# A change to a kernel

A Trainium2 kernel in raw Bass. Each change is traced through the code before it is run; then its result is given, and at the end why.

## The inputs

From the reference program:

~~~python
D_MODEL = 1024
BATCH = 1
SEQ = 256
DEPTH = 1
ATTN_HEAD_DIM = 64
ATTN_HEADS = D_MODEL // ATTN_HEAD_DIM
ATTN_KV_HEADS = ATTN_HEADS // 4
ATTN_GROUP = ATTN_HEADS // ATTN_KV_HEADS
WINDOW = 128
MLSTM_HEADS = 8
MLSTM_V_DIM = D_MODEL // MLSTM_HEADS
MLSTM_QK_DIM = MLSTM_V_DIM // 2
MLSTM_CHUNK = 64
CONV_WIDTH = 4
GATE_SOFTCAP = 15.0
D_FF = ((8 * D_MODEL // 3 + 127) // 128) * 128
FFN_RESIDUAL_WEIGHT = 0.5
NORM_EPS = 1e-6
SZ_AQ = ATTN_HEADS * ATTN_HEAD_DIM
SZ_AK = ATTN_KV_HEADS * ATTN_HEAD_DIM
SZ_AV = ATTN_KV_HEADS * ATTN_HEAD_DIM
SZ_MQ = MLSTM_HEADS * MLSTM_QK_DIM
SZ_MK = MLSTM_HEADS * MLSTM_QK_DIM
SZ_MV = MLSTM_HEADS * MLSTM_V_DIM
SZ_MO = MLSTM_HEADS * MLSTM_V_DIM
SZ_MI = MLSTM_HEADS
SZ_MF = MLSTM_HEADS
SZ_GATES = 2 * D_MODEL
F_OFFSET = SPLIT_POINTS[7]
IN_WIDTH = SPLIT_POINTS[8] + SZ_GATES
MEM_TOKENS = 256
EPS = 1e-6
GLA_HEADS = 4
GLA_DK = 64
GLA_DV = 128
GLA_GATE_RANK = 16
GLA_GATE_NORM = 16.0
GLA_CHUNK = 64
MLA_HEADS = 8
MLA_V = 64
def setup_inputs(seed=0):
    out = dict(first_inputs(seed))
    for name, value in second_inputs(seed + 1).items():
        if name != "x":
            out[name + "_2"] = value
    return out
def setup_inputs(seed=0):
    import zlib
    import numpy as np
    out = dict(_drawn_inputs(seed))
    spreads = {}
    factors = {'attn_sinks': 7.427,
     'mlstm_head_norm': 2.941,
     'norm_mix_2': 3.087,
     'gla_gate_b_2': 2.87,
     'gla_out_norm_2': 7.546,
     'mla_q_a_norm_2': 8.0,
     'mla_kv_a_norm_2': 8.0,
     'mla_q_norm_2': 8.0,
     'mla_k_norm_2': 8.0,
     'norm_xa_2': 8.0,
     'norm_mem_2': 8.0,
     'xa_q_norm_2': 8.0,
     'xa_k_norm_2': 8.0,
     'norm_ffn_2': 13.47,
     'ffn_conv_b_2': 18.749}
    for name, (base, spread) in spreads.items():
        noise = np.random.default_rng([zlib.crc32(name.encode()), seed]).standard_normal(out[name].shape)
        drawn = base * np.exp(spread * noise) if base else spread * noise
        out[name] = __import__('jax').numpy.asarray(drawn.astype(out[name].dtype))
    for name, factor in factors.items():
        out[name] = (out[name] * factor).astype(out[name].dtype)
    return out
~~~

## The kernel

This version passes the check below. Parts that the changes do not touch are left out, as marked.

~~~python
import numpy as np
import concourse.bass as bass
from concourse import mybir
from contextlib import ExitStack
P = 128
T = 256
TB = T // P
D = 1024
DC = D // P
FF = 2816
FC = FF // P
FP = FC // 2
SLAB = 11 * 256
VEC_LOADS, SMALL_LOADS = 27, 11
GW = 256 + 16
# ... lines 16 to 22 left out
V_FFN1, V_MIX, V_FFN2, V_FINAL, V_MIX2, V_XA, V_MEM, V_FFN3 = 0, 8, 16, 24, 32, 40, 48, 56
# ... lines 24 to 35 left out
def first_numbers():
    slab, acc, s, n = {}, {}, 0, 0
# ... lines 38 to 76 left out
WIDE = ("n3", "n8")
# ... lines 78 to 94 left out
def build(nc, A, consts, out):
    f32, f32r, i32 = mybir.dt.float32, mybir.dt.float32r, mybir.dt.int32
    ALU, ACT = mybir.AluOpType, mybir.ActivationFunctionType
    MUL, ADD, SUB, MAX, MIN = ALU.mult, ALU.add, ALU.subtract, ALU.max, ALU.min
    SLAB0, ACC0, SLABS = first_numbers()
    ctx = ExitStack()
    with ctx:
        def sb(name, shape, dt=f32, scope=ctx):
            return scope.enter_context(nc.sbuf_tensor(name, shape, dt))
        sems = {}
        def S(name):
            name = SHARED.get(name, (name, 0))[0]
            if name not in sems:
                sems[name] = ctx.enter_context(nc.semaphore("s_" + name))
            return sems[name]
        def signal(name, count):
# ... lines 111 to 118 stand in the diff
        sq = sb("sq", [P, 4, 512])
        cst = sb("cst", [P, C_ALL])
        vec = sb("vec", [P, 256])
        std = sb("std", [P, 512])
        rstd = sb("rstd", [P, 512])
        bav = sb("bav", [P, 256])
        with ExitStack() as sc:
            bmv = sb("bmv", [P, 1024], scope=sc)
        with ExitStack() as sc:
            xkt = sb("xkt", [P, 2, 512], scope=sc)
        with ExitStack() as sc:
            stt_ = sb("stt_", [P, 3, 2, P], scope=sc)
# ... lines 131 to 188 left out
        with ExitStack() as sc:
            xraw = sb("xraw", [P, TB, D], scope=sc)
        with ExitStack() as sc:
            sigo = sb("sigo", [P, 8, T], scope=sc)
            gate = sb("gate", [P, 16, T], scope=sc)
# ... lines 194 to 216 left out
                mgs = sb("mgs", [P, 512], scope=s2)
            with ExitStack() as s2:
                ch = sb("ch", [P, DC, T], f32r, scope=s2)
                cl = sb("cl", [P, DC, T], f32r, scope=s2)
# ... lines 221 to 228 stand in the diff
                gpad = sb("gpad", [P, 2, T + 2], scope=s2)
                gcv = sb("gcv", [P, 512], scope=s2)
                vraw = sb("vraw", [P, 2, P], scope=s2)
            with ExitStack() as s2:
                memraw = sb("memraw", [P, TB, D], scope=s2)
        with ExitStack() as sc:
# ... lines 235 to 239 left out
            prob2 = sb("prob2", [P, 2, 4, T], scope=sc)
            probT2 = sb("probT2", [P, 2, 512], scope=sc)
            ketok = sb("ketok", [P, TB, 256], scope=sc)
            sog = sb("sog", [P, TB, 512], scope=sc)
            xkf = sb("xkf", [P, 4, T], scope=sc)
# ... lines 245 to 253 left out
                att = sb("att", [P, 2, 512], scope=s1)
                dec = sb("dec", [P, 8], scope=s1)
            with ExitStack() as s1:
                mh = sb("mh", [P, DC, T], f32r, scope=s1)
                ml = sb("ml", [P, DC, T], f32r, scope=s1)
# ... lines 259 to 266 stand in the diff
        def col(n, lo=0, hi=P):
            return vec[lo:hi, n:n + 1]
        def pairs(t, j):
            return t[:, 2 * j:2 * j + 2, :].rearrange("p c t -> p (c t)")
        def rpair(t, j):
            return t[:, :, :].rearrange("p c t -> p (c t)")[:, bass.ds(j * 512, 512)]
        def f(ap):
            return ap.bitcast(f32)
# ... lines 275 to 277 left out
        X_BANKS = (Q[1], Q[2], Q[3], Q[5])
# ... lines 279 to 285 left out
        xtok = ytok
# ... lines 287 to 300 left out
        def lo_ready(eng, s, i, half):
            eng.wait_ge(*signal("w_lo", 2 * s + half + 1 + 4 * i))
        def slab_used(eng, s, i=0, half=1):
            eng.wait_ge(*signal("w_used", 2 * s + half + 1 + 4 * i))
        def acc_freed(eng, n, i=0):
            eng.wait_ge(*signal(f"acc_free{n % 2}", n // 2 + 1 + i))
        def free_sem(n):
            return S(f"acc_free{n % 2}")
        def halves(nk):
            return (0, (nk + 1) // 2), ((nk + 1) // 2, nk)
# ... lines 311 to 322 left out
        VALUES = SLAB0["wkv"] + 1
# ... lines 324 to 340 left out
        def split_hi(act, s, i=0, only=None):
# ... lines 342 to 346 left out
            slot = s % 2
# ... lines 348 to 355 left out
            for half, (a, b) in enumerate(halves(nk)):
# ... lines 357 to 362 left out
                nc.scalar.activation(wh[:, slot, a * nw:b * nw], raw[:, slot, a * nw:b * nw],
                                     ACT.Copy).then_inc(S("w_hi"), 1)
        def split_lo(dve, s, i=0, only=None):
            if s >= SLABS:
                return
            slot = s % 2
# ... lines 369 to 375 left out
            for half, (a, b) in enumerate(halves(nk)):
                if only is not None and half != only:
                    continue
                dve.wait_ge(*signal("w_hi", 2 * s + half + 1 + 4 * i))
                nc.vector.tensor_tensor(wl[:, slot, a * nw:b * nw], raw[:, slot, a * nw:b * nw],
                                        f(wh[:, slot, a * nw:b * nw]), SUB).then_inc(S("w_lo"), 1)
        block = ctx.enter_context(nc.Block())
        @block.sync
        def _(sp):
# ... lines 385 to 454 left out
            def feed_forward(up, down, gate_w, up_w, down_w):
# ... lines 456 to 458 left out
                if s0 == 0:
                    for half in range(2):
                        sp.dma_start(raw[:, 1, half * 1024:(half + 1) * 1024].rearrange("p (k c) -> p k c", k=4),
                                     u[:, 4 * half:4 * half + 4, 0:256]).then_inc(S("raw1" if half else "raw_second"), 16)
# ... lines 463 to 483 left out
            wide = raw[:, VALUES % 2, 0:8 * GW].rearrange("p (k c) -> p k c", k=8)
            sp.dma_start(wide[:, :, 0:256], win[:, :, I_AV:I_AV + 256]).then_inc(S(f"raw{VALUES % 2}"), 16)
            sp.dma_start(wide[:, :, 256:GW], win[:, :, I_MI:I_MI + 16]).then_inc(S("gates_in"), 16)
# ... lines 487 to 500 left out
            sp.dma_start(memraw[:, :, :], A["mem_2"][0].rearrange("(b p) c -> p b c", p=P)).then_inc(S("mem_in"), 16)
# ... lines 502 to 519 left out
            for q in range(3):
                c = slice(q * 256, (q + 1) * 256)
                acc_freed(sp, ACC0["f3d"] + q)
                sp.dma_start(rows_out[:, :, c], xtok[:, :, c]).then_inc(S("stored"), 16)
            for b in range(TB):
                sp.wait_ge(*signal("res", b + 1))
                sp.dma_start(rows_out[:, b, 768:D], xtok[:, b, 768:D]).then_inc(S("stored"), 16)
            sp.wait_ge(*signal("stored", 16 * 5))
        @block.tensor
        def _(pe):
            mm = nc.tensor.matmul
# ... lines 531 to 561 left out
            def norm_everywhere(st):
                pe.wait_ge(*signal(st + "_hs", 1))
                mm(Q[0][:, 0:T], ones, sq[:, 0, 0:T], start=True, stop=True).then_inc(S(st + "_ss"), 1)
            def norm_spread(st):
                pe.wait_ge(*signal(st + "_rc", 1))
                last = 4 if st == "n5" else 2
# ... lines 568 to 587 left out
            def product(s, i, nk, n, xh, xl, k0=0, first=True, last=True, tokens=False,
                        before=None, width=P, part=None, used=(1, 1), nw=256, c0=0, narrow=None, high=None, own=False):
                o, slot = L[n % 2], s % 2
                for half, (ka, kb) in enumerate(halves(nk)):
                    if part is not None and half != part:
                        continue
                    if before is not first_slab:
                        lo_ready(pe, s, i, half)
                    sweeps = ((0, 1, 2),) if high is None else ((0, 2), (1,))
                    for sweep, k in [(sweep, k) for sweep in sweeps for k in range(ka, kb)]:
                        if sweep == (0, 2):
                            high(k)
                        elif before is not None:
                            before(k)
                        if own and k == 0:
                            mm(o[0:32, 0:T], wh[:, slot, c0:c0 + 32], xh[:, k0, :], start=True, stop=True, skip_group_check=True)
                        if narrow is not None and narrow[0] == k:
                            mm(narrow[1][0:32, 0:T], wh[:, slot, k * nw + c0:k * nw + c0 + 32], xh[:, k0 + k, :],
                               start=True, stop=True, skip_group_check=True)
                        for m in range(2):
                            rows = P if m == 0 else width
                            dst = o[0:rows, m * T:(m + 1) * T]
                            st = first and k == 0 and m == 0 and sweep[0] == 0
                            en_ = last and k == nk - 1 and m == 1 and sweep == sweeps[-1]
                            if tokens:
                                c = slice(k * 256, (k + 1) * 256)
                                t = slice(m * P, (m + 1) * P)
                                xa, xb = xh[:, k0 + k, t], xl[:, k0 + k, t]
                                three = ((xa, wh[:, slot, c]), (xb, wh[:, slot, c]), (xa, wl[:, slot, c]))
                            else:
                                c = slice(k * nw + c0 + m * P, k * nw + c0 + m * P + rows)
                                xa, xb = xh[:, k0 + k, :], xl[:, k0 + k, :]
                                three = ((wh[:, slot, c], xa), (wh[:, slot, c], xb), (wl[:, slot, c], xa))
                            for q in sweep:
                                a, b = three[q]
# ... lines 623 to 628 stand in the diff
                product(s, 0, 8, n, xh, xl, before=first_slab if st == "n1" else normed_input(st),
                        high=high_input(st) if st == "n8" else None)
                if st == "n1":
                    product(s + 1, 0, 8, n + 1, xh, xl, before=lambda k: k == 4 and norm_spread(st))
                    return
                if st in WIDE:
                    open_acc(n + 1)
                    product(s + 1, 0, 8, n + 1, xh, xl, before=lambda k: k == 1 and (st == "n8" and rows_of_x(), norm_everywhere(st)))
# ... lines 637 to 639 left out
                if extra is not None:
                    product(s + 1, 0, 8, n + 1, xh, xl, before=lambda k: (late(st)(k), extra(k)))
                else:
                    product(s + 1, 0, 8, n + 1, xh, xl, before=late(st))
            def by_pairs(name, st, xh, xl):
                s, n = SLAB0[name], ACC0[name]
                for k in range(4):
                    open_acc(n + k)
# ... lines 648 to 654 stand in the diff
                        lo_ready(pe, s + r, 0, half)
                        order = [(k, m) for k in range(ka, kb) for m in range(2)]
                        if r + half == 2:
                            order = [(k, m) for m in range(2) for k in range(ka, kb)]
                        for k, m in order:
                            c, t = slice(k * 256, (k + 1) * 256), slice(m * P, (m + 1) * P)
                            xa, xb = hh[:, 11 * r + k, t], hl[:, 11 * r + k, t]
                            for q, (a, b) in enumerate(((xa, wh[:, slot, c]), (xb, wh[:, slot, c]), (xa, wl[:, slot, c]))):
                                ins = mm(banks[m][:, 0:T], a, b, start=r + k + q == 0, stop=r == 1 and k == 10 and q == 2,
                                         skip_group_check=True)
                            if r == 1 and (k, m) == (10, 0):
                                ins.then_inc(S("first_rows"), 1)
                        ins.then_inc(S("w_used"), 1)
            def feed_forward(up, down, st, between=None, tokens=False):
                s, n = SLAB0[up], ACC0[up]
                opening(up, st, ah, al)
                for r in range(2):
                    pe.wait_ge(free_sem(n + r), (n + r - 2) // 2 + 2)
                    product(s + r, 1, 8, n + r, ah, al, narrow=(2, Q[5 if st == "n8" else 4]) if r == 0 else None)
                with pe.Fori(2, FP) as i:
                    for r in range(2):
                        pe.wait_ge(free_sem(n + r), (n + r - 2) // 2 + 1 + i)
                        product(s + r, i, 8, n + r, ah, al)
                s, n = SLAB0[down], ACC0[down]
                for q in range(4):
                    open_acc(n + q)
                    if tokens and q == 3:
                        last_columns(s + 6, n + 3)
                        break
# ... lines 684 to 691 stand in the diff
                def do_scores(u):
                    if u >= 1:
                        pe.wait_ge(*signal(st + "_mx", 4 * u))
                    for hh_ in range(4):
                        q, k = scores(u, hh_)
                        w = k.shape[1]
                        ins = mm(Q[hh_ % 2][:, (hh_ // 2) * 256:(hh_ // 2) * 256 + w], q, k,
                                 start=True, stop=True, skip_group_check=True)
# ... lines 700 to 709 left out
                def do_outputs(u):
# ... lines 711 to 714 left out
                    for lo, hi, o0, hs in outputs:
                        for b in range(units[u]):
# ... lines 717 to 719 left out
                            ins = mm(bank[lo:hi, o0:o0 + P * len(hs)], v, x, start=b == 0 and o0 == 0,
                                     stop=b == units[u] - 1, skip_group_check=True)
                    ins.then_inc(S(st + "_pv"), 1)
                return do_scores, do_transposes, do_outputs
            def turning(n):
                for _ in range(n):
                    mm(Q[0][:, 0:P], stmp[:, 0, 0:P], stmp[:, 0, 0:P], start=True, stop=True, skip_group_check=True)
# ... lines 727 to 731 left out
            def transpose_in(src, st, banks, pieces=range(4)):
                for j in pieces:
                    for c in range(2):
                        for b in range(TB):
                            o = (c * TB + b) * P
                            k = 2 * j + c
                            ins = nc.tensor.transpose(banks[j][:, o:o + P], src[:, b, k * P:(k + 1) * P], ident)
                    ins.then_inc(S(st), 1)
# ... lines 740 to 762 left out
            banks, slot = (L[(n + 1) % 2], Q[5]), VALUES % 2
            for half, (ka, kb) in enumerate(halves(8)):
# ... lines 765 to 772 left out
                ins.then_inc(S("w_used"), 1)
# ... lines 774 to 815 left out
            def m_numerators(g):
# ... lines 817 to 819 left out
                for n, h in enumerate(M_HEADS[g]):
                    first, second = numer(g, 0)[:, n, :], numer(g, 1)[:, n, :]
# ... lines 822 to 825 left out
            def mlstm_hooks(m):
# ... lines 827 to 829 left out
                return {0: lambda k: k == 3 and gate_rows(),
# ... lines 831 to 833 left out
                        19: lambda k: (k == 2 and m_numerators(1), k == 5 and m_numerators(2))}.get(m)
            s, n = SLAB0["wmqk"], ACC0["wmqk"]
            pe.wait_ge(*signal("keys", 1))
            for m in range(MIX):
# ... lines 838 to 847 left out
                product(s + m, 0, 8, n + m, ah, al, tokens=4 <= m < 8, before=mlstm_hooks(m))
            def attention_projection(k):
                open_acc(ACC0["pa"] + k)
                product(SLAB0["pa"] + k, 0, 8, ACC0["pa"] + k, eh, el, before=normed_input("at") if k == 0 else None, own=k in (0, 2))
# ... lines 852 to 861 left out
            m_transposes()
            attention_projection(2)
            attention_projection(3)
            by_pairs("pm", "mo", bh, bl)
            by_pairs("wo", "mg", ch, cl)
# ... lines 867 to 873 stand in the diff
                for b in range(TB):
                    mm(Q[1][:, b:b + 1], sq[:, 2, b * P:(b + 1) * P], ones[:, 0:1], start=b == 0, stop=True,
                       skip_group_check=True)
                pe.wait_ge(*signal("kpe", 1))
                for b in range(TB):
# ... lines 879 to 881 left out
            def query_sums():
                pe.wait_ge(*signal("kv_rd", 1))
                acc_freed(pe, ACC0["w2"] + 1)
                for c in range(2):
                    for b in range(TB):
                        ins = mm(Q[1][:, 2 + b:3 + b], sq[:, 3, c * T + b * P:c * T + (b + 1) * P], ones[:, 0:1],
                                 start=c + b == 0, stop=c == 1, skip_group_check=True)
                ins.then_inc(S("qs_ps"), 1)
            def gate_logits():
                acc_freed(pe, ACC0["w2"])
                for c in range(2):
                    ins = mm(Q[0][:, c * T:(c + 1) * T], w2g[0:16, c * P:(c + 1) * P], alr,
                             start=c == 0, stop=True, skip_group_check=True)
# ... lines 895 to 903 left out
            product(s, 0, 8, n, ah, al, before=normed_input("n5"), high=high_input("n5"), width=64)
            open_acc(n + 1)
            product(s + 1, 0, 8, n + 1, ah, al, before=latent_hook)
# ... lines 907 to 909 left out
            pe.wait_ge(*signal("mem_lo", 4))
            lo_ready(pe, s, 0, 1)
            for j in range(4):
# ... lines 913 to 918 left out
                else:
                    ins.then_inc(S("w_used"), 2)
# ... lines 921 to 924 left out
            for j in range(4):
# ... lines 926 to 936 left out
                else:
                    ins.then_inc(S("w_used"), 2)
# ... lines 939 to 1146 left out
        def _(act):
# ... lines 1148 to 1180 left out
            def stage_loop(name, nslabs, evac, st=None):
                s, n = SLAB0[name], ACC0[name]
                def body(i, last):
                    for r in range(2):
                        if last and r == 1:
# ... lines 1186 to 1188 left out
                        if st is not None and isinstance(i, int) and i == 0 and r == 1:
                            norm_root(st)
                        if evac is not None:
                            slab_used(act, s + r, i)
                            evac(i, r)
                looped(act, nslabs // 2, body, peel=st is not None and nslabs > 2)
            def feed_forward(up, down, st, conv=False, part=None, between=None):
                s, n = SLAB0[up], ACC0[up]
                def body(i, last):
                    if last:
# ... lines 1199 to 1201 left out
                    if isinstance(i, int) and i == 0 and st != "n1":
# ... lines 1203 to 1208 left out
                        A_(sil[:, :], sil[:, :], ACT.Silu).then_inc(S(up + "_si"), 1)
                    if last:
                        split_hi(act, s + 2 * i + 3)
                    else:
# ... lines 1213 to 1218 stand in the diff
                s = SLAB0[down]
                for q in range(4):
                    if q > 0:
                        split_hi(act, s + 2 * q + 1)
                        if part is not None:
                            part(q - 1)
                    if between is not None:
                        between(q)
                    split_hi(act, s + 2 * q + 2)
                if st == "n3":
                    split_hi(act, s + 9, only=0)
                if part is not None:
                    part(3)
            def attention(st, units, prob, probT, sinks=False):
                def exps(u):
                    for h in range(4):
                        act.wait_ge(*signal(st + "_mx", 4 * u + h + 1))
                        w = units[u] * P
                        A_(prob[:, u % 2, h, 0:w], prob[:, u % 2, h, 0:w], ACT.Exp, bias=rmx[:, u % 2, h:h + 1],
                           scale=-1.0, accum_out=rsm[:, u % 2, h:h + 1]).then_inc(S(st + "_ex"), 1)
# ... lines 1239 to 1241 left out
                def transposed(u):
# ... lines 1243 to 1245 left out
                    for b in range(units[u]):
                        ins = A_(probT[:, b, :], Q[2 + b][:, :], ACT.Copy)
# ... lines 1248 to 1250 left out
            def first_load(ka, kb, sem):
                act.dma_start(raw[:, 0, ka * 256:kb * 256].rearrange("p (k c) -> p k c", k=kb - ka),
                              gate1[:, ka:kb, 0:256]).then_inc(S(sem), 16)
            def first_split(ka, kb, sem):
                A_(wh[:, 0, ka * 256:kb * 256], raw[:, 0, ka * 256:kb * 256], ACT.Copy).then_inc(S(sem), 1)
# ... lines 1256 to 1264 left out
            def first_hi(j):
                act.wait_ge(*signal("x_ps", j + 1))
                for c in range(2):
                    ins = A_(ah[:, 2 * j + c, :], X_BANKS[j][:, c * T:(c + 1) * T], ACT.Copy, scale=col(V_FFN1 + 2 * j + c))
# ... lines 1269 to 1280 left out
            A_(wh[:, 1, 0:1024], raw[:, 1, 0:1024], ACT.Copy).then_inc(S("w_hi"), 1)
            split_hi(act, 1, only=1)
            for b in range(TB):
                if b:
                    act.wait_ge(*signal("x_sq", b))
                A_(stmp[:, :, :].rearrange("p a t -> p (a t)"), xraw[:, b, :], ACT.Square, scale=1.0 / 32,
                   accum_out=vv[:, b:b + 1]).then_inc(S("x_sq"), 1)
            act.wait_ge(*signal("x_sq", 2))
            act.wait_ge(*signal("roots", 1))
            act.wait_ge(*signal("first_eps", 1))
            A_(root[:, 0:2], vv[:, 0:2], ACT.Sqrt, bias=vv[:, 2:3]).then_inc(S("n1_sd"), 1)
# ... lines 1292 to 1300 stand in the diff
                for half in range(2):
                    c = slice(16 * half, 16 * half + 16)
                    A_(cosT[:, :, c], quarter[:, :, :], ACT.Sin)
                    ins = A_(sinT[:, :, c], ang[:, :, :], ACT.Sin, scale=1.0 if half else -1.0)
                ins.then_inc(S("sines"), 1)
# ... lines 1306 to 1308 left out
            feed_forward("f1u", "f1d", "n1", between=copies_and_sines, part=lambda j: norm_part("n2", V_MIX, with_gains, j))
            stage_loop("wq", 4, None, st="n2")
            stage_loop("wkv", 2, None)
            def sigmoid(m):
                name, v, dst, k = ("wmo", V_BMO, sigo, m - 8) if m < 12 else ("wg", V_BG, gate, m - 12)
                acc_freed(act, ACC0[name] + k)
                for half in range(2):
                    c = 2 * k + half
                    ins = A_(dst[:, c, :], stmp[:, k % 2, half * T:(half + 1) * T], ACT.Sigmoid, bias=col(v + c))
                ins.then_inc(S("sig"), 1)
            def m_weights(g):
                act.wait_ge(*signal("m_D", g + 1))
                v = w0[:, 4 * g:4 * g + 4, :]
                A_(v, v, ACT.Exp, scale=-1.0)
                v = w1[:, 4 * g:4 * g + 4, :]
                A_(v, v, ACT.Exp, scale=-1.0).then_inc(S("m_w"), 1)
# ... lines 1325 to 1332 left out
            for m in range(MIX):
# ... lines 1334 to 1343 left out
                if m == 1:
# ... lines 1345 to 1347 left out
                    A_(ti[:, T:512], Q[5][0:8, T:512], ACT.Tanh, bias=bif[:, 3:4], scale=1.0 / 15).then_inc(S("if_use"), 1)
                    act.wait_ge(*signal("if_use", 1))
                    A_(lse[:, :], ti[:, T:512], ACT.Exp, scale=-15.0).then_inc(S("m_e"), 1)
# ... lines 1351 to 1360 left out
                elif m == 17:
                    act.wait_ge(*signal("at_yo", 8))
                    for j in range(4):
                        A_(pairs(eh, j), pairs(aq, j), ACT.Copy).then_inc(S("at_hi"), 1)
# ... lines 1365 to 1372 left out
            A_(ssm[:, :, :], ssm[:, :, :], ACT.Sqrt, scale=1.0 / P).then_inc(S("m_sd"), 1)
            split_hi(act, s + 2)
            split_hi(act, s + 3)
            for j in range(4):
                act.wait_ge(*signal("mo_y", j + 1))
                A_(pairs(bh, j), pairs(xn, j), ACT.Copy).then_inc(S("mo_hi"), 1)
            split_hi(act, s + 4)
            s = SLAB0["pm"]
            for k in range(4):
                split_hi(act, s + k + 1)
                act.wait_ge(*signal("mg", k + 1))
                A_(pairs(ch, k), mgs[:, :], ACT.Copy).then_inc(S("mg_hi"), 1)
            updating("wo", lambda j: norm_part("n3", V_FFN2, from_accs("wo"), j))
            def memory_hi(q):
                if q == 0:
                    act.wait_ge(*signal("mem_in", 16))
                    for b in range(TB):
                        if b:
                            act.wait_ge(*signal("mem_sq", b))
                        A_(stmp[:, :, :].rearrange("p a t -> p (a t)"), memraw[:, b, :], ACT.Square, scale=1.0 / 32,
                           accum_out=ms7[:, b:b + 1]).then_inc(S("mem_sq"), 1)
                elif q < 3:
# ... lines 1395 to 1401 stand in the diff
            split_hi(act, s + 1, only=1)
            slab_used(act, s)
            A_(cqh[:, 2, :], L[n % 2][:, 0:T], ACT.Copy, scale=col(V_KVA))
            act.wait_ge(*signal("n5_ps", 3))
            A_(sq[:, 2, 0:T], L[n % 2][:, 0:T], ACT.Square, scale=P ** -0.5).then_inc(S("la_sq"), 1)
# ... lines 1407 to 1419 left out
            for c in range(2):
                A_(cqh[:, c, :], L[n % 2][:, c * T:(c + 1) * T], ACT.Copy, scale=col(V_QA + c))
            A_(sq[:, 3, :], L[n % 2][:, :], ACT.Square, scale=1.0 / 16).then_inc(S("lq_sq"), 1)
# ... lines 1423 to 1429 left out
            def query_squares(j):
# ... lines 1431 to 1434 left out
                A_(qsq[:, j, 0:384], L[(ACC0["uq"] + j) % 2][:, 0:384], ACT.Square).then_inc(S("q_sq"), 1)
            def values_in(j):
                b, g = j % 2, j // 2
                A_(by_head(vm[:, b, g * 256:(g + 1) * 256], 4), by_head(Q[2 + j][:, :], 4)[:, :, 64:P], ACT.Copy,
                   scale=akv[:, b:b + 1]).then_inc(S("vm"), 1)
# ... lines 1440 to 1449 left out
            def token_out(name, k, dst, scale, func=ACT.Copy):
# ... lines 1451 to 1454 left out
                ins.then_inc(free_sem(n), 1)
            def ml_exps(u):
                w = (u % 2 + 1) * P
                for h in range(4):
                    act.wait_ge(*signal("ml_mx", 4 * u + h + 1))
                    A_(prob2[:, u % 2, h, 0:w], prob2[:, u % 2, h, 0:w], ACT.Exp, bias=rmx[:, u % 2, h:h + 1],
                       scale=-1.0, accum_out=rsm[:, u % 2, h:h + 1]).then_inc(S("ml_ex"), 1)
# ... lines 1462 to 1483 left out
            A_(rk[:, :, :], ssk[:, :, :], ACT.Sqrt, bias=eps, scale=1.0 / 96).then_inc(S("k_sd"), 1)
# ... lines 1485 to 1488 left out
            A_(lg[:, :], lg[:, :], ACT.Exp, scale=-1.0).then_inc(S("gl_l"), 1)
# ... lines 1490 to 1500 left out
            A_(lg[:, :], cum[:, :], ACT.Exp, scale=1.0 / 16).then_inc(S("gl_e"), 1)
            act.wait_ge(*signal("gl_e", 1))
            act.wait_ge(*signal("gl_d", 1))
            A_(cum[:, :], cum[:, :], ACT.Exp, scale=-1.0 / 16).then_inc(S("gl_e"), 1)
            A_(zg[:, :], zg[:, :], ACT.Exp, scale=-1.0 / 16).then_inc(S("gl_e"), 1)
# ... lines 1506 to 1514 left out
            A_(ketok[:, :, :].rearrange("p b c -> p (b c)"), Q[5][:, :], ACT.Copy).then_inc(S("gl_ketok"), 1)
# ... lines 1516 to 1537 left out
            def xk_in(r, bank):
                act.wait_ge(*signal("xk_T", r + 1))
                A_(pairs(xkf, r), bank[:, :], ACT.Copy, scale=col(V_XK)).then_inc(S("xk_in"), 1)
# ... lines 1541 to 1572 left out
            def xq_squares(r):
# ... lines 1574 to 1577 left out
                A_(sq[:, 2 + r, :], L[n % 2][:, :], ACT.Square).then_inc(free_sem(n), 1)
            def xa_exps(u):
                for h in range(4):
                    act.wait_ge(*signal("xa_mx", 4 * u + h + 1))
                    A_(prob2[:, u, h, :], prob2[:, u, h, :], ACT.Exp, bias=rmx[:, u, h:h + 1],
                       scale=-1.0, accum_out=rsm[:, u, h:h + 1]).then_inc(S("xa_ex"), 1)
# ... lines 1584 to 1604 left out
            for j in range(2):
                act.wait_ge(*signal("xa_pv", j + 1))
                A_(pairs(mh, j), Q[j][:, :], ACT.Copy).then_inc(S("xo_hi"), 1)
# ... lines 1608 to 1614 left out
            def rows_in(q):
                if q == 0:
                    for k in range(2):
                        act.wait_ge(*signal("res_ps", 2 * k + 1))
                        A_(xtok[:, k, 0:512], Q[1 + 2 * k][:, :], ACT.Copy).then_inc(S("rows_a"), 1)
            feed_forward("f3u", "f3d", "n8", conv=True, between=rows_in)
        @block.vector
        def _(dve):
            V = nc.vector
            steps = [0]
            def link(ins, n=1):
                ins.then_inc(S("dve_step"), 1)
                steps[0] += 1
                dve.wait_ge(*signal("dve_step", steps[0]))
# ... lines 1629 to 1671 left out
            def feed_forward(up, down, st, conv=False, low=None, between=None):
                s, n = SLAB0[up], ACC0[up]
                def body(i, last):
# ... lines 1675 to 1682 left out
                    V.tensor_tensor(gdst, two_t(L[n % 2][:, :]), factor, MUL).then_inc(free_sem(n), 1)
# ... lines 1684 to 1698 left out
                    if last:
                        split_lo(dve, s + 2 * i + 2)
                    elif not isinstance(i, int) or i > 0:
# ... lines 1702 to 1704 left out
                    V.tensor_tensor(hid[:, :], L[(n + 1) % 2][:, :], sil[:, :], MUL).then_inc(free_sem(n + 1), 1)
                    if last:
# ... lines 1707 to 1710 left out
                    V.tensor_tensor(rpair(hl, i), hid[:, :], f(rpair(hh, i)), SUB).then_inc(S(up + "_hl"), 1)
# ... lines 1712 to 1714 left out
                for q in range(4):
# ... lines 1716 to 1718 left out
                    if st == "n3" and q == 3:
                        split_lo(dve, s + 9, only=0)
                    if conv:
                        rows_added(q)
                    else:
# ... lines 1724 to 1730 stand in the diff
                    if between is not None:
                        between(q)
                if low is not None:
# ... lines 1734 to 1740 stand in the diff
                        V.tensor_copy(xtok[:, k, 512:D], Q[2 + 2 * k][:, :]).then_inc(S("rows_d"), 1)
                    dve.wait_ge(*signal("rows_a", 2))
# ... lines 1743 to 1756 stand in the diff
                    V.tensor_tensor(rpair(xT, i * 2 + r), L[(n + r) % 2][:, :], rpair(xT, i * 2 + r), ADD)\
                        .then_inc(free_sem(n + r), 1)
                return evac
            def attention(st, units, prob, scale, mask, yout, sink=None):
                def maxima(u):
# ... lines 1762 to 1765 left out
                    for h in range(4):
                        V.tensor_tensor_reduce(out=prob[:, u % 2, h, 0:w], in0=Q[h % 2][:, (h // 2) * 256:(h // 2) * 256 + w],
                                               in1=mask(units[u]), scale=-scale, scalar=sink(u, h) if sink else 3.0e38,
                                               op0=ADD, op1=MIN, accum_out=rmx[:, u % 2, h:h + 1]).then_inc(S(st + "_mx"), 1)
                    if sink:
                        dve.wait_ge(*signal(st + "_mx", 4 * u + 4))
                        g = u // 2
                        V.tensor_tensor(rs2[:, u % 2, :], rmx[:, u % 2, :], nsink[:, 4 * g:4 * g + 4], SUB)\
                            .then_inc(S(st + "_sk"), 1)
                def divide(u):
                    w = units[u] * P
                    dve.wait_ge(*signal(st + "_ex", 4 * u + 4))
                    if sink:
                        dve.wait_ge(*signal(st + "_se", u + 1))
                        link(V.tensor_tensor(rsm[:, u % 2, :], rsm[:, u % 2, :], rs2[:, u % 2, :], ADD))
                    link(V.reciprocal(rin[:, u % 2, :], rsm[:, u % 2, :]))
# ... lines 1782 to 1793 left out
            def first_low(j):
# ... lines 1795 to 1798 left out
                ins.then_inc(S("n1_lo"), 1)
            def first_rest(ka, kb, made, sem, count=1):
                c = slice(ka * 256, kb * 256)
                dve.wait_ge(*signal(made, count))
                V.tensor_tensor(wl[:, 0, c], raw[:, 0, c], f(wh[:, 0, c]), SUB).then_inc(S(sem), 1)
# ... lines 1804 to 1843 left out
            def scaled_out(name, k, dst):
                slab_used(dve, SLAB0[name] + k)
                V.tensor_tensor(dst, two_t(L[(ACC0[name] + k) % 2][:, :]), factor, MUL).then_inc(free_sem(ACC0[name] + k), 1)
# ... lines 1847 to 1877 left out
            banks = (L[(n + 1) % 2], Q[5])
# ... lines 1879 to 1882 left out
            ins.then_inc(free_sem(n + 1), 1)
# ... lines 1884 to 1892 left out
            def values_out(k):
# ... lines 1894 to 1898 left out
                ins.then_inc(free_sem(ACC0["wmv"] + k), 1)
# ... lines 1900 to 1904 left out
            def conv(c):
                part = std[:, (c % 2) * T:(c % 2 + 1) * T]
# ... lines 1907 to 1914 left out
            def m_gates():
# ... lines 1916 to 1922 left out
                V.tensor_tensor(gm[:, :], Gc[:, :], Mx[:, :], SUB).then_inc(S("m_gm"), 1)
# ... lines 1924 to 1997 left out
            def attention_out(k):
                slab_used(dve, SLAB0["pa"] + k)
                V.tensor_tensor(pairs(gate, k), L[(ACC0["pa"] + k) % 2][:, :], pairs(gate, k), MUL)\
                    .then_inc(free_sem(ACC0["pa"] + k), 1)
# ... lines 2002 to 2004 left out
            link(V.scalar_tensor_tensor(dcol[:, :, :], dcol[:, :, :], P * EPS, dcol[:, :, :], MUL, MUL))
# ... lines 2006 to 2013 left out
            lows("mo", xn, bh, bl, 4)
# ... lines 2015 to 2019 left out
            for k in range(4):
# ... lines 2021 to 2023 left out
                V.tensor_tensor(mgb[:, :], L[n % 2][:, :], pairs(gate, 4 + k), MUL).then_inc(free_sem(n), 1)
                acc_freed(dve, n)
                V.tensor_tensor(mgs[:, :], mgb[:, :], pairs(gate, k), ADD).then_inc(S("mg"), 1)
                dve.wait_ge(*signal("mg_hi", k + 1))
                V.tensor_tensor(pairs(cl, k), mgs[:, :], f(pairs(ch, k)), SUB).then_inc(S("mg_lo"), 1)
            updating("wo", add_to_x("wo", SLAB0["wo"], ACC0["wo"]), lambda j: norm_low("n3", V_FFN2, j))
            def memory_lo(q):
                if q == 0:
                    dve.wait_ge(*signal("mem_sq", 2))
                    V.tensor_scalar(e7[:, :], ms7[:, 0:2], EPS, EPS, ADD, MUL).then_inc(S("e7"), 1)
                elif q < 3:
                    for j in (2 * q - 2, 2 * q - 1):
# ... lines 2036 to 2042 stand in the diff
            split_lo(dve, s + 1, only=1)
            slab_used(dve, s)
            dve.wait_ge(*signal("la_sq", 1))
            V.tensor_copy(kr[32:64, :], L[n % 2][32:64, T:512]).then_inc(S("kpe"), 1)
            V.scalar_tensor_tensor(cql[:, 2, :], L[n % 2][:, 0:T], col(V_KVA), f(cqh[:, 2, :]), MUL, SUB).then_inc(S("la_lo"), 1)
            split_lo(dve, s + 2)
            dve.wait_ge(*signal("n5_ss", 1))
            link(V.tensor_scalar(vv[:, 2:4], Q[0][:, T:T + 2], EPS, None, ADD))
# ... lines 2051 to 2068 left out
            link(V.tensor_tensor(ktmp[:, :, 16:32], kpt[:, :, 0:16], sinT[:, :, 16:32], MUL))
            link(V.tensor_tensor(kpt[:, :, :], kpt[:, :, :], cosT[:, :, :], MUL))
            link(V.tensor_tensor(kpt[:, :, :], kpt[:, :, :], ktmp[:, :, :], ADD))
# ... lines 2072 to 2075 left out
            V.tensor_tensor(alr, L[n % 2][0:16, T:512], rstd[0:16, 0:T], MUL).then_inc(free_sem(n), 1)
# ... lines 2077 to 2085 left out
            ins.then_inc(free_sem(n), 1)
# ... lines 2087 to 2099 left out
            def query_in(j):
                b, g, n = j % 2, j // 2, ACC0["uq"] + j
                dve.wait_ge(*signal("q_sq", j + 1))
                V.tensor_tensor(by_head(qt[:, b, g * 384:(g + 1) * 384], 4), by_head(L[n % 2][:, 0:384], 4),
                                gq96[:, :].rearrange("p (a e) -> p a e", a=1).broadcast_to([P, 4, 96]), MUL).then_inc(free_sem(n), 1)
# ... lines 2105 to 2238 left out
            def xk_out(r):
                n = ACC0["xk"] + r
                slab_used(dve, SLAB0["xk"] + r)
                V.tensor_copy(xkt[:, r, :], L[n % 2][:, :]).then_inc(free_sem(n), 1)
# ... lines 2243 to 2253 left out
            ins.then_inc(free_sem(n0 + 1), 1)
# ... lines 2255 to 2258 left out
            V.tensor_tensor(qd[:, :, :], two_t(L[n0 % 2][:, :]), two_t(lg[:, :]), MUL).then_inc(free_sem(n0 + 2), 1)
# ... lines 2260 to 2309 left out
            def xq_in(r):
                n = ACC0["xq"] + r
                slab_used(dve, SLAB0["xq"] + r)
                V.tensor_scalar(pairs(xqt, r), L[n % 2][:, :], col(V_XQ), None, MUL).then_inc(S("xq_y"), 1)
# ... lines 2314 to 2345 left out
            def xo_low(j):
                dve.wait_ge(*signal("xo_hi", j + 1))
                V.tensor_tensor(pairs(ml, j), Q[j][:, :], f(pairs(mh, j)), SUB).then_inc(S("xo_lo"), 1)
            def xo_added(k):
                n = ACC0["xo"] + k
                slab_used(dve, SLAB0["xo"] + k // 2, half=k % 2)
                V.tensor_tensor(pairs(xT, k), L[n % 2][:, :], pairs(xT, k), ADD).then_inc(free_sem(n), 1)
# ... lines 2353 to 2369 left out
        def _(pool):
            G = nc.gpsimd
            def norm_pairs(st):
                for j in range(1, 4):
# ... lines 2374 to 2379 left out
                    if st == "n5":
# ... lines 2381 to 2384 left out
                        G.tensor_tensor(pairs(xn, 0), pairs(xn, 0), pairs(xn, j), ADD).then_inc(S("n5_ps2"), 1)
# ... lines 2386 to 2456 left out
~~~

## The check

Each version is built for the chip and then run in the instruction-level simulator with its race detector on. The run must end, and the outputs must be finite and agree with the reference within bounds. A version can fail by a data race, a semaphore race, a deadlock, NaN or inf, wrong values, a read of memory that it has not written, or a refusal by the build. The simulator fills memory that was never written with NaN and refuses most reads of bytes that still belong to an earlier tile. The race detector takes semaphore waits and drains, with what follows from them, as order. Queue order serves between TensorE's matmuls and transposes, except in the row-tile case below; on another engine it does not order a compute instruction's write after an earlier compute instruction's read, whatever the distance. It also counts as data races, when nothing orders them, two engines on one PSUM bank and 32-partition quadrant, reads included; two matmuls from different row tiles of one tiling mode into one bank and quadrant; and two Pool instructions in which different Q7 cores both read or both write the same 16 partitions, the cores being counted from each operand's start partition. A wait on an engine's compute instruction covers its earlier compute instructions. Most reads of SBUF or PSUM bytes last written under another tensor's name are refused, padding included.

## Change 1, to the kernel above

~~~diff
--- before.py
+++ after.py
@@ -111,8 +111,8 @@
             return S(name), SHARED.get(name, (name, 0))[1] + count
         raw = sb("raw", [P, 2, SLAB])
         half = sb("half", [P, 16])
-        wh = sb("wh", [P, 2, SLAB], f32r)
-        wl = sb("wl", [P, 2, SLAB], f32r)
+        w_both = sb("w_both", [P, 2, 2, SLAB], f32r)
+        wh, wl = w_both[:, 0], w_both[:, 1]
         rest = sb("rest", [P, 16])
         xT = sb("xT", [P, DC, T])
         xn = sb("xn", [P, DC, T])
@@ -221,8 +221,8 @@
         mo = sb("mo", [P, DC, T], f32r)
         mlo = sb("mlo", [P, DC, T], f32r)
         with ExitStack() as sc:
-            hh = sb("hh", [P, FC, T], f32r, scope=sc)
-            hl = sb("hl", [P, FC, T], f32r, scope=sc)
+            h_both = sb("h_both", [P, 2, FC, T], f32r, scope=sc)
+            hh, hl = h_both[:, 0], h_both[:, 1]
             sil = sb("sil", [P, 512], scope=sc)
             hid = sb("hid", [P, 512], scope=sc)
             with ExitStack() as s2:
@@ -259,8 +259,12 @@
                 xqt = sb("xqt", [P, 4, T], scope=s1)
                 xv = sb("xv", [P, TB, 512], scope=s1)
                 probT3 = sb("probT3", [P, 2, 512], scope=s1)
-        L = [ctx.enter_context(nc.psum_tensor(f"acc{i}", [P, 512], f32)) for i in range(2)]
-        Q = [ctx.enter_context(nc.psum_tensor(f"part{i}", [P, 512], f32)) for i in range(6)]
+        two_accs, two_sides, two_more = (ctx.enter_context(nc.psum_tensor(n, [P, 1024], f32)) for n in ("acc", "part0", "part1"))
+        L = [two_accs[:, i * 512:(i + 1) * 512] for i in range(2)]
+        Q = [two_sides[:, 0:512], two_more[:, 0:512], two_more[:, 512:1024]]
+        Q += [ctx.enter_context(nc.psum_tensor(f"part{i}", [P, 512], f32)) for i in (3, 4)]
+        Q.append(two_sides[:, 512:1024])
+        DOWN = (two_sides, two_accs, two_sides, two_more)
         ident = cst[:, C_ID:C_ID + P]
         ones = cst[:, C_ONE:C_ONE + P]
         eps = cst[:, C_EPS:C_EPS + 1]
@@ -623,6 +627,27 @@
                                 ins = mm(dst, a, b, start=st and q == 0, stop=en_ and q == sweep[-1], skip_group_check=True)
                     if used[half]:
                         ins.then_inc(S("w_used"), used[half])
+            def paired_product(s, banks, k0, tokens, kick=None):
+                slot = s % 2
+                for half, (ka, kb) in enumerate(halves(11)):
+                    lo_ready(pe, s, 0, half)
+                    for k in range(ka, kb):
+                        if kick is not None and kick[0] == k:
+                            mm(kick[1][0:32, 0:T], wh[:, slot, k * 256:k * 256 + 32], hh[:, k0 + k, :],
+                               start=True, stop=True, skip_group_check=True)
+                        for m in range(2):
+                            o = banks[:, m * 512:(m + 1) * 512]
+                            if tokens:
+                                c, t = slice(k * 256, (k + 1) * 256), slice(m * P, (m + 1) * P)
+                                wide = hh[:, k0 + k, t], w_both[:, :, slot, c]
+                                rest = hl[:, k0 + k, t], wh[:, slot, c]
+                            else:
+                                c = slice(k * 256 + m * P, k * 256 + (m + 1) * P)
+                                wide = wh[:, slot, c], h_both[:, :, k0 + k, :]
+                                rest = wl[:, slot, c], hh[:, k0 + k, :]
+                            mm(o.rearrange("p (a t) -> p a t", a=2), *wide, start=k0 + k == 0, stop=False, skip_group_check=True)
+                            ins = mm(o[:, 0:T], *rest, start=False, stop=k0 + k == FC - 1, skip_group_check=True)
+                    ins.then_inc(S("w_used"), 1)
             def opening(name, st, xh, xl, extra=None):
                 s, n = SLAB0[name], ACC0[name]
                 open_acc(n)
@@ -648,7 +673,7 @@
                     product(s + k, 0, 8, n + k, xh, xl, before=normed_input(st) if k == 0 else None,
                             narrow=(3, Q[5]) if (name, k) == ("pm", 0) else None)
             def last_columns(s, n):
-                banks = (L[n % 2], Q[5])
+                banks = (L[n % 2], Q[1])
                 for r in range(2):
                     slot = (s + r) % 2
                     for half, (ka, kb) in enumerate(halves(11)):
@@ -684,8 +709,12 @@
                     for r in range(2):
                         if q == 0:
                             pe.wait_ge(*signal(up + "_hl", FP if r else 6))
-                        product(s + 2 * q + r, 0, 11, n + q, hh, hl, k0=11 * r, first=r == 0, last=r == 1, tokens=tokens,
-                                narrow=(1, Q[0]) if (st, q, r) in (("n1", 0, 1), ("n3", 1, 0)) else None)
+                        if (st, q, r) == ("n1", 0, 0):
+                            pe.wait_ge(*signal("x_ok", 4))
+                        if (st, q, r) == ("n3", 3, 0):
+                            pe.wait_ge(*signal("mem_lo", 2))
+                        paired_product(s + 2 * q + r, DOWN[q], 11 * r, tokens,
+                                       kick={("n1", 0, 1): (1, Q[3]), ("n3", 1, 0): (0, L[0])}.get((st, q, r)))
                         if between is not None:
                             between(q, r)
             def attention(st, units, scores, prob, probT, values, outputs):
@@ -867,7 +896,7 @@
             def memory_in(q, r):
                 if (q, r) == (0, 1):
                     pe.wait_ge(*signal("mem_in", 16))
-                    transpose_in(memraw, "mem_ps", Q[2:6])
+                    transpose_in(memraw, "mem_ps", Q[1:5])
             feed_forward("f2u", "f2d", "n3", between=memory_in)
             def key_sums():
                 pe.wait_ge(*signal("la_sq", 1))
@@ -1213,6 +1242,10 @@
                         split_hi(act, s + 3, i)
                     acc_freed(act, n + 1, i)
                     A_(rpair(hh, i), hid[:, :], ACT.Copy).then_inc(S(up + "_hh"), 1)
+                    if st == "n1" and isinstance(i, int) and i == 0:
+                        for j in range(4):
+                            act.wait_ge(*signal("n1_lo", j + 1))
+                            A_(pairs(xT, j), X_BANKS[j][:, :], ACT.Copy).then_inc(S("x_ok"), 1)
                 if st != "n1":
                     split_hi(act, s + 1)
                 looped(act, FP, body, peel=True)
@@ -1292,9 +1325,6 @@
             win = A["w_in"][0].rearrange("(k p) c -> p k c", p=P)
             win2 = A["w_in_2"][0].rearrange("(k p) c -> p k c", p=P)
             def copies_and_sines(q):
-                if q == 0:
-                    for j in range(4):
-                        A_(pairs(xT, j), X_BANKS[j][:, :], ACT.Copy).then_inc(S("x_ok"), 1)
                 if q != 3:
                     return
                 act.wait_ge(*signal("angles", 1))
@@ -1395,7 +1425,7 @@
                     for j in (2 * q - 2, 2 * q - 1):
                         act.wait_ge(*signal("mem_ps", j + 1))
                         for c in range(2):
-                            ins = A_(mo[:, 2 * j + c, :], Q[2 + j][:, c * T:(c + 1) * T], ACT.Copy, scale=col(V_MEM + 2 * j + c))
+                            ins = A_(mo[:, 2 * j + c, :], Q[1 + j][:, c * T:(c + 1) * T], ACT.Copy, scale=col(V_MEM + 2 * j + c))
                         ins.then_inc(S("mem_hi"), 1)
             feed_forward("f2u", "f2d", "n3", part=lambda j: norm_part("n5", V_MIX2, from_accs("f2d"), j), between=memory_hi)
             s, n = SLAB0["w2"], ACC0["w2"]
@@ -1724,7 +1754,9 @@
                         if st == "n1":
                             dve.wait_ge(*signal("x_ok", q + 1))
                         slab_used(dve, s + 2 * q + 1)
-                        V.scalar_tensor_tensor(pairs(xT, q), L[(n + q) % 2][:, :], 0.5, pairs(xT, q),
+                        side = DOWN[q][:, :].rearrange("p (m a t) -> p m a t", m=2, a=2)
+                        link(V.scalar_tensor_tensor(xT[:, 2 * q:2 * q + 2, :], side[:, :, 1, :], 0.5, xT[:, 2 * q:2 * q + 2, :], MUL, ADD))
+                        V.scalar_tensor_tensor(xT[:, 2 * q:2 * q + 2, :], side[:, :, 0, :], 0.5, xT[:, 2 * q:2 * q + 2, :],
                                                MUL, ADD).then_inc(free_sem(n + q), 1)
                     if low is not None and q > 0:
                         low(q - 1)
@@ -1734,7 +1766,7 @@
                     low(3)
             def rows_added(q):
                 s, n, c = SLAB0["f3d"] + 2 * q + 1, ACC0["f3d"] + q, slice(q * 256, (q + 1) * 256)
-                acc = L[n % 2][:, :].rearrange("p (b c) -> p b c", b=TB)
+                side = DOWN[q][:, :].rearrange("p (b a c) -> p b a c", b=TB, a=2)
                 if q == 0:
                     for k in range(2):
                         dve.wait_ge(*signal("res_ps", 2 * k + 2))
@@ -1743,14 +1775,15 @@
                     dve.wait_ge(*signal("rows_d", 2))
                 if q < 3:
                     slab_used(dve, s)
-                    V.tensor_tensor(xtok[:, :, c], acc, xtok[:, :, c], ADD).then_inc(free_sem(n), 1)
+                    link(V.tensor_tensor(xtok[:, :, c], side[:, :, 1, :], xtok[:, :, c], ADD))
+                    V.tensor_tensor(xtok[:, :, c], side[:, :, 0, :], xtok[:, :, c], ADD).then_inc(free_sem(n), 1)
                     return
                 for b in range(TB):
                     if b == 0:
                         dve.wait_ge(*signal("first_rows", 1))
                     else:
                         slab_used(dve, s)
-                    V.tensor_tensor(xtok[:, b, c], (L[n % 2], Q[5])[b][:, 0:T], xtok[:, b, c], ADD).then_inc(S("res"), 1)
+                    V.tensor_tensor(xtok[:, b, c], (L[n % 2], Q[1])[b][:, 0:T], xtok[:, b, c], ADD).then_inc(S("res"), 1)
             def add_to_x(name, s, n):
                 def evac(i, r):
                     slab_used(dve, s + r, i)
@@ -2036,7 +2069,7 @@
                         dve.wait_ge(*signal("mem_hi", j + 1))
                         for c in range(2):
                             k = 2 * j + c
-                            ins = V.scalar_tensor_tensor(mlo[:, k, :], Q[2 + j][:, c * T:(c + 1) * T], col(V_MEM + k), f(mo[:, k, :]), MUL, SUB)
+                            ins = V.scalar_tensor_tensor(mlo[:, k, :], Q[1 + j][:, c * T:(c + 1) * T], col(V_MEM + k), f(mo[:, k, :]), MUL, SUB)
                         ins.then_inc(S("mem_lo"), 1)
             feed_forward("f2u", "f2d", "n3", low=lambda j: norm_low("n5", V_MIX2, j), between=memory_lo)
             s, n = SLAB0["w2"], ACC0["w2"]
~~~

### Trace

1. Hunks in order.
 - `wh`, `wl` become views of `w_both` [P,2,2,SLAB].
 - `hh`, `hl` become views of `h_both` [P,2,FC,T].
 - PSUM becomes three two-bank tensors plus `part3`, `part4`; `L`, `Q` are rebuilt and `DOWN` added.
 - `paired_product` is new on TensorE: `w_both`, `h_both`, two banks, `w_used`.
 - `last_columns` takes `Q[1]` instead of `Q[5]`.
 - The down loop calls `paired_product`, with new PE waits on `x_ok` 4 and `mem_lo` 2, and kicks into `Q[3]` and `L[0]`.
 - Memory transposes move from `Q[2:6]` to `Q[1:5]`, with both readers.
 - The `x_ok` copies move from down q=0 to the first up iteration, behind `n1_lo`.
 - DVE evacuation becomes two instructions over `DOWN[q]`, the first under `link`; `rows_added` likewise, its last read from `Q[1]`.

2. Space and views. PSUM: 3 tensors of 1024 fp32 take 6 banks, plus 2, which is exactly 8. SBUF: 2·2·SLAB and 2·FC·T elements equal the former pairs, so nothing grows. `w_both[:, 0]` is [P,2,SLAB], and `wh[:, slot, c]` keeps its meaning. In `rpair(hh, i)`, "p c t -> p (c t)" still merges, because c steps by T inside one half. Bank map: `two_accs` = L0,L1; `two_sides` = Q0,Q5; `two_more` = Q1,Q2. No bank serves two names.

3. Arithmetic of `paired_product`. Non-token: `wide = wh[...], h_both[:, :, k0 + k, :]` moves [P,2,256], so columns 0:256 receive wh·hh and 256:512 wh·hl; `rest` adds wl·hh to 0:T. Token: stationary hh against `w_both[:, :, slot, c]` gives hh·wh and hh·wl; `rest` adds hl·wh. The three products appear once each. Output is 512 fp32, one bank, and the moving width is 512; both are at the limits the Trainium skill's TensorE page gives.

4. Do the written bits hold? Each m has its own bank: `o = banks[:, m * 512:(m + 1) * 512]`. At r=0,k=0 `start=k0 + k == 0` clears and overwrites all 512 columns in each bank; at r=1 k0=11, so no start recurs. The trip k0+k=21 sets stop on `rest`. Columns T:512 never see stop, but the PSUM page says `last_mm` changes nothing on hardware, and the earlier `product` set stop only for its m=1 half under the same `skip_group_check=True`. The bits are consistent.

5. Are operands and slabs ready? `lo_ready(pe, s, 0, half)` covers w_lo, which DVE makes after waiting on `w_hi`. For q=0, r=0, `_hl` 6 means pairs 0..5, chunks 0..11, and r=0 reads 0..10; r=1 waits FP=11, covering 21. `w_used` rises once per half, as `product` did with `used=(1, 1)`.

6. Are the banks free, down q by q? The body of `open_acc` is not printed; the printed up loop has the rhythm of waiting for accumulation n−2.
 - q=0 uses Q0,Q5 and waits for n−2.
 - q=1 uses both L banks: n−2 was awaited at q=0, n−1 here.
 - q=2 reuses Q0,Q5 after n is freed, by the second DVE read; `link` orders the first before it.
 - q=3 uses Q1,Q2.
 - The next phase opens L at n+4 on n+2, and DVE's wait-covered order puts n+1's reads before that. Q0 and Q5 are also free there.
Reads of Q1,Q2 at n+3 precede `key_sums`: it waits `la_sq`, which follows `slab_used(act, s)` for a product that needs the input pair updated at n+3.

7. f1. Could PE overwrite `X_BANKS` (Q1,Q2,Q3,Q5) too early? PE waits `x_ok` 4 before q=0, ahead of Q5, the Q3 kick at r=1 and Q1,Q2 at q=3. Could ACT and DVE read one bank together? ACT waits `n1_lo` j+1 before copying pair j, and `n1_lo` follows `first_low`. Could that wait hang? It comes after `acc_freed(act, n + 1, i)` for i=0, and the freed accumulation needed PE to consume the lows. No cycle. DVE still waits `x_ok` q+1, and xT has no printed earlier writer. `SHARED` is not printed, so an offset for `x_ok` cannot be checked. Q0's norm reader precedes DVE's gating products, and `_hl` covers it.

8. f2. Transposes after q=0,r=1 write Q1..Q4 while q=0 evacuates Q0,Q5: different banks. Readers use `Q[1 + j]` on ACT at `mem_ps`, then on DVE at `mem_hi`, consistently. Before q=3 PE waits `mem_lo` 2, so Q1 (j=0) and Q2 (j=1) have been read by both engines. Deadlock? DVE does j=0,1 in `between(1)` after q=1's evacuation; ACT does them in its own `between(1)`, needing `mem_ps` from PE after q=0 and `part(0)` from q=0's evacuation. Nothing there needs q=3. The `L[0]` kick at q=1,k=0 comes before that bank's `start`, which overwrites it.

9. f3. `rows_of_x` data in Q1..Q4 is read at q=0 by ACT (Q1,Q3) and DVE (Q2,Q4), while PE uses Q0,Q5. Does `last_columns` overwrite Q1 too soon? DVE waits `rows_a` 2 before freeing accumulation q=0, and PE's opening at q=2 waits for that free; so ACT's Q1 read is ordered. Its other bank, L[(n+3)%2], is covered by n+1 freed at q=3. For `res` b=0 DVE reads L while PE writes Q1; `first_rows` follows the last m=0 product. Separate banks.

10. DVE evacuation. `side[:, :, 1, :]` is [P,2,256] over two banks, and the Advanced Details page allows reading multiple PSUM banks in one instruction. Only one tensor input is in PSUM, and outputs are fp32 SBUF. The DVE page warns that same-engine read-after-write is unsafe without a wait; `link` increments `dve_step` and waits before the second add reads xT or xtok. These loops are Python loops, so `steps[0]` stays right. Side 1 plus side 0, each times 0.5, equals the old value; `rows_added` adds both.

11. Weighing: no printed line leaves a failure. The riskiest new access is f2's q=3 overwriting Q1,Q2 while memory data sits there, closed by `pe.wait_ge(*signal("mem_lo", 2))`; next is f1's Q5, closed by `x_ok` 4. Residual doubt lies in unprinted semaphore sharing and hook banks. The forecast is a pass.

Verdict before the run: it passes the check (chance of passing: 80 in 100).

### Result

The version passed the check. It also gave the right result on a Trainium2 chip.

## Why change 1 passed

A near version failed with a data race:

~~~text
PsumBankConflict: PSUM bank conflict (core 0): Activation READ(part0) and the earlier PE WRITE(part0) both use PSUM bank 3, partitions 0-31, and nothing orders them: the earlier instruction is PE instruction #1108 and engine Activation is only synchronized with PE instructions through #1084.
Prior Instruction I-914 :  PE Matmult out=[dt.float32@part0_set+512:[[1024, 128], [1, 256]]] in=[dt.float32r@h_both_set+1280:[[11264, 128], [1, 256]], dt.float32r@w_both_set+7040:[[11264, 128], [1, 128]]] start_tensor_calc=False stop_tensor_calc=False tile_size=(128, 128) tile_position=(0, 0)  update:S[s_w_used]++1
[cut]
~~~

From that version to this one:

~~~diff
--- before.py
+++ after.py
@@ -710,4 +710,6 @@
                         if q == 0:
                             pe.wait_ge(*signal(up + "_hl", FP if r else 6))
+                        if (st, q, r) == ("n1", 0, 0):
+                            pe.wait_ge(*signal("x_ok", 4))
                         if (st, q, r) == ("n3", 3, 0):
                             pe.wait_ge(*signal("mem_lo", 2))
@@ -1241,4 +1243,8 @@
                     acc_freed(act, n + 1, i)
                     A_(rpair(hh, i), hid[:, :], ACT.Copy).then_inc(S(up + "_hh"), 1)
+                    if st == "n1" and isinstance(i, int) and i == 0:
+                        for j in range(4):
+                            act.wait_ge(*signal("n1_lo", j + 1))
+                            A_(pairs(xT, j), X_BANKS[j][:, :], ACT.Copy).then_inc(S("x_ok"), 1)
                 if st != "n1":
                     split_hi(act, s + 1)
@@ -1320,7 +1326,4 @@
             win2 = A["w_in_2"][0].rearrange("(k p) c -> p k c", p=P)
             def copies_and_sines(q):
-                if q == 0:
-                    for j in range(4):
-                        A_(pairs(xT, j), X_BANKS[j][:, :], ACT.Copy).then_inc(S("x_ok"), 1)
                 if q != 3:
                     return
~~~

The place most easily broken is the first down product. `DOWN[0]` is `two_sides`, so its second bank is `Q[5]`, and `X_BANKS = (Q[1], Q[2], Q[3], Q[5])` still holds the input's transposes there until ACT copies them into `xT`. Here the copies stand in the first up iteration, each behind `act.wait_ge(*signal("n1_lo", j + 1))`, and PE takes `pe.wait_ge(*signal("x_ok", 4))` before its first product into that bank. The fourth increment follows the read of `Q[5]`, so that read is done before PE writes.

The near version lacks that wait and keeps the copies in `copies_and_sines` at q == 0. Its message shows ACT reading `part0` while a PE matmul wrote `part0_set+512`, with ACT synchronized only through PE #1084 and the conflict at #1108. Offset 512 is `two_sides[:, 512:1024]`, that is `Q[5]`; the reader is the j = 3 copy, since the lines that cure the fault move or wait on the `X_BANKS` copies alone. The deciding rule is the PSUM page's and the check's: two engines on one bank and 32-partition quadrant need an order. By the message ACT reached that copy without needing the down product: #1085 to #1108 are the 24 matmuls of its first half (6 chunks, 2 banks, 2 matmuls each), and ACT was synchronized only through #1084. So PE's wait on `x_ok` puts that read before the product, and the early placement does so too: the copies now precede ACT's later `_hh` copies, which DVE waits for before the `_hl` increments that PE awaits. The chip run of this version was right.

The trace in hindsight. The forecast was right. Step 7 decided it: it named Q5 under `X_BANKS` and closed it with the `x_ok` 4 wait; step 11 ranks that second, behind `mem_lo`, although the near run broke at Q5. Step 4's printed trip holds: 11 + 10 = 21 = FC - 1. Step 6 rested on the unprinted body of `open_acc`, step 7 on the unprinted `SHARED`, and steps 7 and 8 on unprinted hook bodies; step 7's claim that freeing the accumulation needed PE to consume the lows rests on the unprinted body of `first_slab`, the hook that `opening` takes for "n1". The pass settles, for the simulator, the doubts over bank release, the `n1_lo` cycle and the shared semaphore count.

To carry over. When an accumulator is moved onto PSUM banks that an earlier phase filled, find the last reader of each bank on every engine and the wait that puts it before the first new matmul there.
